# A change to a kernel

A Trainium2 kernel in Tile. Each change is traced through the code before it is run; then its result is given, and at the end why.

## The inputs

From the reference program:

~~~python
D_MODEL = 1024
BATCH = 1
SEQ = 512
DEPTH = 1
CHUNK = 64
Q_BLOCK = 128
D_A = D_MODEL // 2
N_A = 64
H_A = D_A // N_A
LORA_W = max(32, int(round(1.8 * D_A ** 0.5 / 32)) * 32)
LORA_A = max(32, int(round(1.8 * D_A ** 0.5 / 32)) * 32)
LORA_G = max(32, int(round(0.6 * D_A ** 0.8 / 32)) * 32)
LNX_EPS = 64e-5
D_B = D_MODEL // 2
HD_B = 64
H_B = D_B // HD_B
D_FF = ((8 * D_MODEL // 3 + 255) // 256) * 256
RMS_EPS = 1e-6
SHIFT_COLS = 3 * D_A + LORA_W + LORA_A + LORA_G
FOX_COLS = 3 * D_B + H_B
IN_COLS = SHIFT_COLS + FOX_COLS + 2 * D_MODEL
kernel_name = "rwkv7_fox_gated_macaron_block"
_drawn_inputs = setup_inputs
def setup_inputs(seed: int = 0) -> dict:
    key = jax.random.key(seed)
    ks = jax.random.split(key, 28)
    L = DEPTH
    f32 = jnp.float32
    def nrm(k, shape, scale):
        return jax.random.normal(k, shape, f32) * scale
    def gain(k, shape):
        return 1.0 + 0.05 * jax.random.normal(k, shape, f32)
    return {
        "x": nrm(ks[0], (BATCH, SEQ, D_MODEL), 1.0),
        "ffn1_norm": gain(ks[1], (L, D_MODEL)),
        "ffn1_w1": nrm(ks[2], (L, D_MODEL, D_FF), D_MODEL ** -0.5),
        "ffn1_w3": nrm(ks[3], (L, D_MODEL, D_FF), D_MODEL ** -0.5),
        "ffn1_w2": nrm(ks[4], (L, D_FF, D_MODEL), D_FF ** -0.5),
        "mix_norm": gain(ks[5], (L, D_MODEL)),
        "w_in": nrm(ks[6], (L, D_MODEL, IN_COLS), D_MODEL ** -0.5),
        "shift_mu": jax.random.uniform(ks[7], (L, SHIFT_COLS), f32),
        "rwkv_w0": jax.random.uniform(ks[8], (L, D_A), f32, -6.5, -1.5),
        "rwkv_w_up": nrm(ks[9], (L, LORA_W, D_A), 0.5 * LORA_W ** -0.5),
        "rwkv_a0": nrm(ks[10], (L, D_A), 0.1),
        "rwkv_a_up": nrm(ks[11], (L, LORA_A, D_A), LORA_A ** -0.5),
        "rwkv_g_up": nrm(ks[12], (L, LORA_G, D_A), LORA_G ** -0.5),
        "rwkv_k_k": 0.85 + 0.05 * jax.random.normal(ks[13], (L, D_A), f32),
        "rwkv_k_a": gain(ks[14], (L, D_A)),
        "rwkv_r_k": nrm(ks[15], (L, H_A, N_A), 0.1),
        "rwkv_lnx_g": gain(ks[16], (L, D_A)),
        "rwkv_lnx_b": nrm(ks[17], (L, D_A), 0.02),
        "rwkv_proj": nrm(ks[18], (L, D_A, D_MODEL), D_A ** -0.5),
        "fox_f_bias": 2.0 + 0.5 * jax.random.normal(ks[19], (L, H_B), f32),
        "fox_q_norm": gain(ks[20], (L, HD_B)),
        "fox_k_norm": gain(ks[21], (L, HD_B)),
        "fox_proj": nrm(ks[22], (L, D_B, D_MODEL), D_B ** -0.5),
        "w_out": nrm(ks[23], (L, D_MODEL, D_MODEL), D_MODEL ** -0.5),
        "ffn2_norm": gain(ks[24], (L, D_MODEL)),
        "ffn2_w1": nrm(ks[25], (L, D_MODEL, D_FF), D_MODEL ** -0.5),
        "ffn2_w3": nrm(ks[26], (L, D_MODEL, D_FF), D_MODEL ** -0.5),
        "ffn2_w2": nrm(ks[27], (L, D_FF, D_MODEL), D_FF ** -0.5),
        "final_norm": gain(jax.random.fold_in(key, 99), (D_MODEL,)),
    }
def setup_inputs(seed=0):
    import zlib
    import numpy as np
    out = dict(_drawn_inputs(seed))
    spreads = {}
    factors = {'rwkv_w_up': 8.0,
     'rwkv_a0': 5.371,
     'rwkv_k_k': 4.188,
     'rwkv_k_a': 3.855,
     'rwkv_lnx_g': 4.191,
     'rwkv_lnx_b': 8.0,
     'fox_q_norm': 7.86,
     'fox_k_norm': 8.0,
     'ffn2_norm': 3.047}
    for name, (base, spread) in spreads.items():
        noise = np.random.default_rng([zlib.crc32(name.encode()), seed]).standard_normal(out[name].shape)
        drawn = base * np.exp(spread * noise) if base else spread * noise
        out[name] = __import__('jax').numpy.asarray(drawn.astype(out[name].dtype))
    for name, factor in factors.items():
        out[name] = (out[name] * factor).astype(out[name].dtype)
    return out
~~~

## The kernel

This version passes the check below. Parts that the changes do not touch are left out, as marked.

~~~python
import math
from contextlib import ExitStack
import concourse.bass as bass
import concourse.tile as tile
from concourse import mybir
from concourse.masks import make_identity
from concourse._compat import with_exitstack
F32 = mybir.dt.float32
F32R = mybir.dt.float32r
BF16 = mybir.dt.bfloat16
AF = mybir.ActivationFunctionType
ALU = mybir.AluOpType
AX = mybir.AxisListType
PSUM = bass.MemoryType.PSUM
DRAM = bass.MemoryType.DRAM
P = 128
T = 512
D = 1024
KD = D // P
# ... lines 20 to 22 left out
NP = DA // P
C = 32
# ... lines 25 to 36 left out
COL_Q = COL_W + 160
COL_KF = COL_Q + 512
COL_VF = COL_KF + 512
COL_F = COL_VF + 512
COL_GA = COL_F + 8
COL_GB = COL_GA + D
@with_exitstack
def kernel_body(
# ... lines 45 to 47 left out
    rwkv_lnx_g, rwkv_lnx_b, rwkv_proj, fox_f_bias, fox_q_norm, fox_k_norm, fox_proj,
    w_out, ffn2_norm, ffn2_w1, ffn2_w3, ffn2_w2, final_norm, out,
):
    nc = tc.nc
    class Queued:
        def __init__(q, eng, on=True):
            q.eng, q.last, q.on = eng, None, on
        def __getattr__(q, name):
            do = getattr(q.eng, name)
            def call(*a, **kw):
                with tc.issue_after(q.last.ins) if q.last else ExitStack():
                    q.last = do(*a, **kw)
                return q.last
# ... lines 61 to 63 left out
    def written(on):
        for e in (dve, act, pe):
            e.on, e.last = on, None
    cp = ctx.enter_context(tc.tile_pool(name="cp", bufs=1))
    xp = ctx.enter_context(tc.tile_pool(name="xp", bufs=1))
# ... lines 69 to 71 left out
    pr = ctx.enter_context(tc.tile_pool(name="pr", bufs=3, space=PSUM))
    pf = ctx.enter_context(tc.tile_pool(name="pf", bufs=3, space=PSUM))
    dp = ctx.enter_context(tc.tile_pool(name="dp", bufs=1, space=DRAM))
    def bank(name, pool_=None):
        pool_ = pool_ or pm
        return pool_.tile([P, T], F32, tag="b", name=name)
# ... lines 78 to 86 left out
    bonesr = cp.tile([P, P], F32R, name="bonesr")
    bones = bonesr[:].bitcast(F32)
# ... lines 89 to 91 left out
    center = cp.tile([P, P], F32R, name="center")
    dve.scalar_tensor_tensor(center[:], bones, -1.0 / 64, ident[:], op0=ALU.mult, op1=ALU.add)
    epsr = cp.tile([P, 1], F32, name="epsr")
    dve.memset(epsr[:], RMS_EPS)
    epsl = cp.tile([P, 1], F32, name="epsl")
    dve.memset(epsl[:], LNX_EPS)
# ... lines 98 to 102 left out
    def load_raw(aps, kt, n):
        raw = wp.tile([P, kt, n], F32, tag="raw", name="raw", bufs=3)
        for c0, src in aps:
            loads.append(nc.sync.dma_start(raw[:, :, c0:c0 + src.shape[1]],
                                           src.rearrange("(k p) c -> p k c", p=P)))
        return raw
    def split_w(raw, kt, n, eng=None, hi_eng=None):
        hi = wp.tile([P, kt, n], F32R, tag="whi", name="whi", bufs=2)
        lo = wp.tile([P, kt, n], F32R, tag="wlo", name="wlo", bufs=2)
        (hi_eng or act).copy(hi[:], raw[:])
        (eng or dve).tensor_tensor(lo[:], raw[:], hi[:].bitcast(F32), op=ALU.subtract)
        return hi, lo
    def load_w(aps, kt, n, eng=None):
        return split_w(load_raw(aps, kt, n), kt, n, eng)
    def mm3(ps, whi, wlo, xhi, xlo, first, last, onto=False):
        pe.matmul(ps, whi, xhi, start=first, stop=False, skip_group_check=onto)
        pe.matmul(ps, whi, xlo, start=False, stop=False, skip_group_check=onto)
        return pe.matmul(ps, wlo, xhi, start=False, stop=last, skip_group_check=onto)
    def ln_act(out, in_, **kw):
# ... lines 122 to 131 stand in the diff
        cast = act.copy(dst_hi, src) if hi_eng == "act" else dve.tensor_copy(dst_hi, src)
        dve.tensor_tensor(dst_lo, src, dst_hi.bitcast(F32), op=ALU.subtract)
        return cast
    def f32(ap):
        return ap.bitcast(F32)
    edge = ctx.enter_context(tc.tile_pool(name="edge", bufs=1, side="right"))
    edge.tile([P, 48], F32, name="edge")
    xctx = ExitStack()
    rtp = xctx.enter_context(tc.tile_pool(name="xr1", bufs=1, side="right"))
    xQ = [rtp.tile([P, 4, T], F32, name=f"xT{c}") for c in range(KD // 4)]
    xT = [xQ[c // 4][:, c % 4] for c in range(KD)]
    pairs = {}
    def pair(n, c, turn=0):
        if c % 2 == 0:
            tag = f"x{n}{(c // 2 + turn) % 4}"
            pairs[n, c // 2] = xp.tile([P, 2, T], F32R, tag=tag, name=f"x{n}{c}")
        return pairs[n, c // 2][:, c % 2]
    class Norm:
        def __init__(s, gain, turn=0):
            s.hi, s.lo, s.gain, s.n, s.place = [None] * KD, [None] * KD, gain, 0, turn
            s.acc = None
            s.rstd = None
        def scale(s, c, eng=None, src=None):
            g = pc(s.gain + c)
            src = xT[c][:] if src is None else src
            hi, lo = pair("h", c, s.place), pair("l", c, s.place)
            if eng is act:
                high = act.activation(hi[:], src, AF.Copy, scale=g)
            else:
                high = dve.tensor_scalar(hi[:], src, g, None, op0=ALU.mult)
            low = dve.scalar_tensor_tensor(lo[:], src, g, hi[:].bitcast(F32),
                                           op0=ALU.mult, op1=ALU.subtract)
            s.hi[c], s.lo[c] = hi, lo
            return high, low
        def square(s, c, eng=None, src=None):
            src = xT[c][:] if src is None else src
            if s.n == 0:
                s.acc = xp.tile([P, T], F32, tag="acc", name="acc", bufs=2)
                act.activation(s.acc[:], src, AF.Square)
            else:
                sq = tmp("sq")
                act.activation(sq[:], src, AF.Square)
                if s.n < KD - 1:
                    s.tail = (eng or pool).tensor_tensor(s.acc[:], s.acc[:], sq[:], op=ALU.add)
                else:
                    s.last = sq
            s.n += 1
        def add(s, c):
            s.scale(c)
            s.square(c)
        def parts(s, a=act, v=dve):
            if s.last is not None:
                v.tensor_tensor(s.acc[:], s.acc[:], s.last[:], op=ALU.add)
            s.sum = tmp("shi", dt=F32R), tmp("slo", dt=F32R)
            a.copy(s.sum[0][:], s.acc[:])
            v.tensor_tensor(s.sum[1][:], s.acc[:], f32(s.sum[0][:]), op=ALU.subtract)
        def cols(s, ps, whi, wlo, m, holes=(), ks=range(KD), begin=True, end=True):
            mms = []
            for k in ks:
                with tc.issue_after(holes.pop(0).ins) if holes else ExitStack():
                    mms.append(mm3(ps, whi[:, k, 0:m], wlo[:, k, 0:m], s.hi[k][:], s.lo[k][:],
                                   begin and k == ks[0], end and k == ks[-1]))
            return mms
# ... lines 195 to 199 left out
    tc.keep_in_program_order(act.preload_act_table_set("natural_log_exp_and_others"))
    warm = bank("warm", pf)
    for _ in range(5):
        pe.matmul(warm[:, 0:P], ones, ones, start=True, stop=True)
    gtp = bank("gtp", pr)
# ... lines 205 to 207 left out
    with tc.tile_pool(name="x0", bufs=1) as x0:
# ... lines 209 to 212 left out
        fhi, flo = [[x0.tile([P, KD, P], F32R, name=f"fw{n}{i}") for i in range(2)] for n in ("hi", "lo")]
        first = [bank(f"f{i}") for i in range(2)]
# ... lines 215 to 225 left out
        def turn(c):
            xps[c] = bank("xtp", (pr, pf)[c % 2])
            for b in range(NB):
                qpe.transpose(xps[c][:, b * P:(b + 1) * P], xin[c][:, b, :], ident[:])
        def x_hi(c):
            nrm.hi[c] = pair("h", c)
            from_ = xps[c][:]
            if c % 2:
                qact.activation(nrm.hi[c][:], from_, AF.Copy, scale=pc(PAR_FFN1 + c))
            else:
                qdve.tensor_scalar(nrm.hi[c][:], from_, pc(PAR_FFN1 + c), None, op0=ALU.mult)
        def x_lo(c):
            nrm.lo[c] = pair("l", c)
            from_ = xps[c][:]
            qdve.scalar_tensor_tensor(nrm.lo[c][:], from_, pc(PAR_FFN1 + c), f32(nrm.hi[c][:]),
                                      op0=ALU.mult, op1=ALU.subtract)
        def x_copy(c):
            qact.copy(xT[c][:], xps[c][:])
        def w_hi(i, h):
            k = slice(*HEAD[h])
            qact.copy(fhi[i][:, k], fraw[i][:, k])
        def w_lo(i, h):
            k = slice(*HEAD[h])
            qdve.tensor_tensor(flo[i][:, k], fraw[i][:, k], f32(fhi[i][:, k]), op=ALU.subtract)
        def mul(i, c, which=(0, 1, 2)):
            for n in which:
                w_, x_ = ((fhi, nrm.hi), (fhi, nrm.lo), (flo, nrm.hi))[n]
                qpe.matmul(first[i][:], w_[i][:, c, :], x_[c][:], start=c == 0 and n == 0, stop=c == KD - 1 and n == 2)
        def square(c):
            if c == 0:
                nrm.acc = xp.tile([P, T], F32, tag="acc", name="acc", bufs=2)
                qact.activation(nrm.acc[:], xT[c][:], AF.Square)
            else:
                nrm.last = tmp("sq")
                qact.activation(nrm.last[:], xT[c][:], AF.Square)
        def add():
            qdve.tensor_tensor(nrm.acc[:], nrm.acc[:], nrm.last[:], op=ALU.add)
# ... lines 263 to 292 left out
        for c in range(2, KD):
# ... lines 294 to 303 left out
            elif c < 6:
                square(c - 2 if c == 2 else c - 3)
                if c > 2:
                    add()
            elif c == 6:
                second = [split_w(load_raw([(0, ffn1_w1[0][:, P:2 * P])], KD, P), KD, P, qdve, hi_eng=qact)]
# ... lines 310 to 314 left out
        for c in range(3, KD):
            square(c)
            add()
        nrm.last = None
        raw = load_raw([(0, ffn1_w3[0][:, P:2 * P])], KD, P)
        hi, lo = [wp.tile([P, KD, P], F32R, tag=tag, name=tag, bufs=2) for tag in ("whi", "wlo")]
        qact.copy(hi[:], raw[:])
        qdve.tensor_tensor(lo[:], raw[:], f32(hi[:]), op=ALU.subtract)
        nrm.parts(qact, qdve)
        second.append((hi, lo))
# ... lines 325 to 344 left out
        rows = xp.tile([PAR_N, P], F32, tag="rstd", name="rows")
# ... lines 346 to 367 left out
    KH, TH, LO, HI = KF // 2, T // 2, slice(0, D // 2), slice(D // 2, D)
    BLOCKS, EARLY = (KF - 2) // 4, 2
    class Seven:
# ... lines 371 to 378 left out
        def second(s, g):
            d = s.lo[g][:, :, TH:]
            dve.tensor_tensor(d, d, s.hi[g][:, :, TH:], op=ALU.subtract)
# ... lines 382 to 402 left out
        def load(s, n, g):
            r, c, more = PARTS[n]
            src = s.rows(r, g)[:, :, (LO, HI)[c]]
# ... lines 406 to 414 left out
        def out(s, ps, b, cols, by):
            o = s.O[b][:, cols]
            s.summed = dve.scalar_tensor_tensor(o, ps, by, o, op0=ALU.mult, op1=ALU.add)
# ... lines 418 to 420 left out
        def run(s):
            tc.keep_in_program_order(act.preload_act_table_set("natural_log_exp_and_others"))
            X, Y, Z, V = s.banks
            def mm(ps, n, i, k, fresh, cols=slice(0, T)):
                qh, ql = [t[:, k % 4, i * P:(i + 1) * P] for t in s.q[n % 2][k // 4]]
                wh, wl = [t[:, k % 2, cols] for t in s.slots[k // 2]]
# ... lines 427 to 491 left out
    class Wide:
# ... lines 493 to 519 left out
        def block(s, b, n, h):
            r, c, more = PARTS[n]
            k0, c0 = (4 * r + 2 * h) * P, (2 + 4 * b) * P
# ... lines 523 to 526 left out
        def add(s, to, b, n, h):
# ... lines 528 to 603 left out
        def turn(s, fs, half):
# ... lines 605 to 609 left out
            for f in fs:
                cols = slice(half * TH, (half + 1) * TH)
# ... lines 612 to 619 left out
        def finish(s, m):
# ... lines 621 to 633 left out
            def scaled(to, func):
                for i in range(2):
                    act.activation(to[i], X[i][:], func, scale=s.rc[:, i:i + 1])
# ... lines 637 to 665 left out
        def gate(s, m):
            b, n = s.order[m]
            if n == 6 and b >= EARLY:
                for t in s.p[b]:
                    act.activation(t, t, AF.Silu)
# ... lines 671 to 674 left out
        def gated(s, j):
            h, t = s.seven.hidden(j), s.sa[j]
            act.activation(t, t, AF.Silu)
            dve.tensor_tensor(h, h, t, op=ALU.mult)
        def unit(s, ps, w, ks=range(KD)):
# ... lines 680 to 688 left out
        def root(s):
# ... lines 690 to 692 left out
            nrm.rstd = xp.tile([P, T], F32, tag="rstd", name="rstd")
# ... lines 694 to 702 left out
        def blocks(s, pa, pb, more):
# ... lines 704 to 721 left out
            for m, (b, n) in enumerate(s.order):
                apart = n == 4 and (b < EARLY or b == end)
                early = m < 2 * EARLY
                ps = s.X[b % 2] if n in (0, 2, 3, 5) or early else s.X[(b + 1) % 2] if n == 6 or apart else s.Y[b % 2]
                onto = n in (2, 3, 5) or (n == 6 and early) or (n == 4 and not apart)
                last = m + 2 >= len(s.order)
                if last:
                    sv.slots += s.ring[2 * m % 4:2 * m % 4 + 2]
                for h in range(2):
                    wh, wl = s.ring[(2 * m + h) % 4]
# ... lines 732 to 776 left out
    mix = Norm(PAR_MIX, 2)
# ... lines 778 to 815 left out
        act.activation(rc, rc, AF.Ln, bias=epsr[:, 0:1], scale=1.0 / D)
        act.activation(rc, rc, AF.Exp, scale=-0.5)
# ... lines 818 to 821 left out
    def spread_root(dg, behind):
        ps = bank("rows", pr)
        with tc.issue_after(behind.ins):
            pe.matmul(ps[:], ones, dg[:], start=True, stop=True)
        mix.rstd = xp.tile([P, T], F32, tag="rstd", name="rstd")
# ... lines 827 to 836 left out
    with tc.tile_pool(name="hp", bufs=1) as hp:
# ... lines 838 to 845 left out
        pe.last, dve.last, act.last = qpe.last, qdve.last, qact.last
# ... lines 847 to 863 left out
    def win(c0, n=P):
        return [(0, W[:, c0:c0 + n])]
    nrm2 = Norm(PAR_FFN2)
    with ExitStack() as mx:
        rp = mx.enter_context(tc.tile_pool(name="rp", bufs=1))
        holes = []
# ... lines 870 to 894 left out
        mms = mix.cols(psa[0:72, :], *wa, 72, [seven1.turned] * 2, ks=(4, 5), end=False)
        tail(seven1, mms[-1])
        mms = mix.cols(psa[0:72, :], *wa, 72, [seven1.turned] * 2, ks=(6, 7), begin=False, end=False)
        mms = mix.cols(psg[0:96, :], *wg, 96, [mms[-1]] * 4, ks=range(4, KD), end=False)
        mms = mix.cols(psa[0:72, :], *wa, 72, [mms[-1]] * 4, ks=range(4), begin=False)
        mms = mix.cols(psg[0:96, :], *wg, 96, [mms[-1]] * 4, ks=range(4), begin=False)
# ... lines 901 to 919 left out
        lg = tmp("lg")
        lgsave = dp.tile([96, T], F32, name="lgsave")
        fz = la
        def normed(ps, rows=P):
            u = tmp("u")
            dve.tensor_tensor(u[0:rows, :], ps[0:rows, :], mix.rstd[0:rows, :], op=ALU.mult)
            return u
# ... lines 927 to 935 left out
        act.on, act.last = True, None
        ready[2 * DA] = load_w(win(2 * DA), KD, P)
        lw, lx = [codes[:, i] for i in range(2)]
        act.copy(lw[q0], la[q0, :])
        act.copy(lw[q2], la[q0, :])
        dve.tensor_tensor(lw[q1], la[q0, :], f32(lw[q0]), op=ALU.subtract)
        act.copy(lx[q1], la[q1, :])
        act.copy(lx[q0], la[q1, :])
        dve.tensor_tensor(lx[q2], la[q1, :], f32(lx[q1]), op=ALU.subtract)
# ... lines 945 to 948 left out
        for o, c0, mu in ((spare[2], DA, 4), (spare[3], 0, 0)):
            ps = bank("pk", pf)
            spread = mix.cols(ps[:], *ready.pop(c0), P)
            shifted(o, normed(ps), P, PAR_MU + mu)
        za = []
        for p in range(NP):
            za.append((zslots[2 * p], zslots[2 * p + 1]))
            for i, (w_, x_, par0, o) in enumerate(((uw, lw, PAR_W0, zslots[2 * p]), (ux, lx, PAR_A0, zslots[2 * p + 1]))):
                ps = bank("pz", (pr, pf)[i])
                with tc.issue_after(spread[2 * p + i].ins):
                    pe.matmul(ps[:], w_[0:96, p * P:(p + 1) * P], x_[0:96, :], start=True, stop=True)
                tc.keep_in_program_order(act.activation(o, ps[:], AF.Sigmoid, bias=pc(par0 + p)))
        logs = tc.keep_in_program_order(act.preload_act_table_set("natural_log_exp_and_others"))
        xctx.close()
        fctx = ExitStack()
        vtp = fctx.enter_context(tc.tile_pool(name="vtp", bufs=1, side="right"))
        pctx = ExitStack()
        t2 = pctx.enter_context(tc.tile_pool(name="t2", bufs=1, side="right"))
        cmask = t2.tile([P, T], F32, name="cmask")
# ... lines 968 to 972 left out
        V4 = rp.tile([P, NP, T], F32, name="V4", tag="V4")
        vs = [V4[:, p] for p in range(NP)]
# ... lines 975 to 977 left out
        def prep(name, p, n=T):
            if p % 2 == 0:
                return alt[name]
            t = t2.tile([P, n], F32, name=name, tag=name)
            return t[:]
        def work(name, dt=F32):
            late = name in ("kka", "rk", "bon")
            return t2.tile([P, T], dt, name=name, tag="sb" if late else "sa", bufs=3 if late else 5)
        def column(c0, p, o, mu):
            ps = bank("pk")
            mms = mix.cols(ps[:], *(ready.pop(c0 + p * P, None) or load_w(win(c0 + p * P), KD, P)), P)
            u = t2.tile([P, T], F32, name="u", tag="u", bufs=3)
            dve.tensor_tensor(u[:], ps[:], mix.rstd[:], op=ALU.mult)
            shifted(o, u, P, PAR_MU + mu + p)
            return mms
        gsave = dp.tile([2 * KD, P, T], F32, name="gsave")
        class Columns:
            def __init__(s, name, at):
                s.ps = bank(name)
                s.w = load_w(win(at), KD, P)
            def go(s, ks=range(KD), behind=()):
                s.mms = mix.cols(s.ps[:], *s.w, P, [behind] if behind else [], ks, ks[0] == 0, ks[-1] == KD - 1)
                return s.mms[-1]
        class Gate(Columns):
            def __init__(s, m):
                s.m = m
                super().__init__("pgt", COL_GA + m * P)
            def out(s, plain=False):
                g = xp.tile([P, T], F32, tag="acc", name="gs", bufs=2)
                if plain:
                    dve.tensor_copy(g[:], s.ps[:])
                elif s.m < NP:
                    dve.tensor_tensor(g[:], s.ps[:], mix.rstd[:], op=ALU.mult)
                else:
                    act.copy(g[:], s.ps[:])
                nc.gpsimd.dma_start(gsave[s.m], g[:])
        def plain_gate(m):
            gate = Gate(m)
            gate.go()
            gate.out()
            return gate.mms
        after = []
        def step(p):
            if p % 3 == 0:
                k, r = spare[2], spare[3]
            else:
                k, r = [t2.tile([P, T], F32, name=f"{n}{p}")[:] for n in "kr"]
            v = vs[p]
# ... lines 1026 to 1030 left out
            act.activation(kk[:], k[:], AF.Copy, scale=pc(PAR_KK + p))
            sq = work("ksq")
            act.activation(sq[:], kk[:], AF.Square)
            hi, lo = work("khi", F32R), work("klo", F32R)
            split(hi[:], lo[:], sq[:])
            t = work("kt")
            act.activation(t[:], a[:], AF.Identity, bias=nka[:, p:p + 1], scale=pc(PAR_KA + p))
            dve.scalar_tensor_tensor(k[:], t[:], 1.0, k[:], op0=ALU.add, op1=ALU.mult)
            with tc.issue_after(after[-1].ins) if after else ExitStack():
                dve.tensor_tensor_scan(cz[:], cmask[:], cz[:], initial=0.0, op0=ALU.mult, op1=ALU.add)
# ... lines 1041 to 1043 left out
            with tc.issue_after(logs.ins):
                act.activation(Pi[:], cz[:], AF.Exp, scale=DEC)
                act.activation(Pp[:, :, 1:C + 1], ch(cz), AF.Exp, scale=-DEC)
            pool.tensor_copy(PC[:, p, :], Pp[:, :, C])
            after.append(dve.tensor_tensor(BK[:, :, 1, :], ch(k), ch(Pi), op=ALU.mult))
            mms = column(0, p, r, 0) if p else spread
            ps = bank("pn", pf)
            with tc.issue_after(mms[2].ins):
                pe.matmul(ps[:], bonesr[:], hi[:], start=True, stop=False)
                pe.matmul(ps[:], bonesr[:], lo[:], start=False, stop=True)
            rn = work("krn")
            act.activation(rn[:], ps[:], AF.Relu, bias=tiny[:, 1:2])
            with tc.issue_after(logs.ins):
                act.activation(rn[:], rn[:], AF.Ln, bias=tiny[:, 0:1])
            act.activation(rn[:], rn[:], AF.Exp, scale=-0.5)
            dve.tensor_tensor(kk[:], kk[:], rn[:], op=ALU.mult)
# ... lines 1060 to 1070 left out
            mms = plain_gate(p)
            gps = [pr.tile([P, 8, 2, C], F32, tag="b", name="gp") for _ in range(2)]
            for a_ in range(2):
                with tc.issue_after(mms[5].ins):
# ... lines 1075 to 1096 left out
            ps = bank("pn", pr)
            hi, lo = work("rhi", F32R), work("rlo", F32R)
            split(hi[:], lo[:], rk[:])
            with tc.issue_after(gm.ins):
                pe.matmul(ps[:], bonesr[:], hi[:], start=True, stop=False)
                pe.matmul(ps[:], bonesr[:], lo[:], start=False, stop=True)
            bon = work("bon")
            dve.tensor_tensor(bon[:], ps[:], v[:], op=ALU.mult)
            act.activation(bon[:], bon[:], AF.Identity, bias=pc(PAR_LB + p))
# ... lines 1106 to 1109 left out
        t2 = fctx.enter_context(tc.tile_pool(name="fx", bufs=1, side="right"))
# ... lines 1111 to 1113 left out
        TT = t2.tile([P, 2 * T], F32, tag="pt", name="TT")
# ... lines 1115 to 1117 left out
        prod = t2.tile([P, C * C // 4], F32, name="prod", tag="tr", bufs=2)
        for t in range(C - 1):
            n, m = t + 1, C - 1 - t
            pv = prod[:, 0:n * m].rearrange("p (a b) -> p a b", b=m)
            dve.tensor_tensor(pv, TT[:, 0:n, t:t + 1].broadcast_to([P, n, m]),
                              Lu[:, t, n:C].unsqueeze(1).broadcast_to([P, n, m]), op=ALU.mult)
            inv = dve.tensor_tensor(TT[:, 0:n, n:C], TT[:, 0:n, n:C], pv, op=ALU.add)
        tw = nc.scalar.dma_start(Td[:], TT)
        Tb = Tall[:].rearrange("p (a c t) -> p a c t", a=2, c=NC)
        tv = Td[:].rearrange("(q i u) s t -> q i s u t", q=2, i=2)
        for i in range(2):
            for q in range(2):
                o = i * 64 + q * C
                nc.gpsimd.dma_start(
                    Tb[o:o + C].rearrange("p a c t -> p (a c) t")[:, :, q * C:(q + 1) * C], tv[q, i])
        def heads():
            return [(p, q) for p in range(NP) for q in range(2)]
        def half(q):
# ... lines 1136 to 1150 stand in the diff
                c0, s.par0 = ((COL_Q, PAR_Q), (COL_KF, PAR_K))[n]
                s.o = t2.tile([P, T], F32, name=f"qk{c0}{p}", tag=f"qk{c0}{p}")
                s.at = c0 + p * P
            def weights(s):
                super().__init__("pq", s.at)
            def load(s, holes=()):
                s.weights()
                mix.cols(s.ps[:], *s.w, P, holes)
            def out(s):
                dve.tensor_tensor(s.o[:], s.ps[:], mix.rstd[:], op=ALU.mult)
            def high(s):
                s.hi = s.part(0) if s.part else tmp("shi", dt=F32R)
                act.copy(s.hi[:], s.sq[:])
            def square(s):
                s.sq = tmp("qsq")
                act.activation(s.sq[:], s.o[:], AF.Square)
            def sum(s, behind=None):
                lo = s.part(1) if s.part else tmp("slo", dt=F32R)
                dve.tensor_tensor(lo[:], s.sq[:], f32(s.hi[:]), op=ALU.subtract)
                s.ps = bank("pq2", pf)
                with tc.issue_after(behind.ins) if behind else ExitStack():
                    for i, part in enumerate((s.hi, lo)):
                        last = pe.matmul(s.ps[:], bonesr[:], part[:], start=i == 0, stop=i == 1)
                return last
            def log(s):
                s.rn = tmp("qrn")
                act.activation(s.rn[:], s.ps[:], AF.Ln, bias=epsr[:, 0:1], scale=1.0 / 64)
            def root(s):
                qks["last"] = act.activation(s.rn[:], s.rn[:], AF.Exp, scale=-0.5)
            def scale(s):
                dve.scalar_tensor_tensor(s.o[:], s.o[:], pc(s.par0), s.rn[:], op0=ALU.mult, op1=ALU.mult)
# ... lines 1182 to 1185 left out
        def load_qk(p, holes=()):
            rows = [Rows(p, n) for n in range(2)]
            for r in rows:
                r.load(holes)
# ... lines 1190 to 1192 left out
            for r in rows:
                each([r], "log", "root", "scale")
            qks[p] = [r.o for r in rows]
        qks = {}
        vw = [load_w([(0, W[k0 * P:(k0 + 2) * P, COL_VF:COL_VF + 512])], 2, 512, dve) for k0 in range(0, KD, 2)]
        vt = []
        vps = [bank(f"pv{b}", q_) for b, q_ in zip(range(NB), (pm, pm, pf, pf))]
        for kg, (wh, wl) in enumerate(vw):
            for b in range(NB):
                bs = slice(b * P, (b + 1) * P)
                for k in range(2):
                    kk = kg * 2 + k
                    mm3(vps[b][:], mix.hi[kk][:, bs], mix.lo[kk][:, bs], wh[:, k, :], wl[:, k, :],
                        kk == 0, kk == KD - 1)
        for b in range(NB):
            o = vtp.tile([P, T], F32, name=f"vt{b}", tag=f"vt{b}")
            act.activation(o[:], vps[b][:], AF.Copy, scale=rc[:, b:b + 1])
            vt.append(o)
# ... lines 1211 to 1213 left out
        nf = t2.tile([P, T], F32, name="nf", tag="tr", bufs=2)
        act.activation(nf[FR, :], fz[FR, :], AF.Abs)
        act.activation(nf[FR, :], nf[FR, :], AF.Exp, scale=-1.0)
        act.activation(nf[FR, :], nf[FR, :], AF.Ln, bias=onec[FR, 0:1])
        klc = [t2.tile([P, T], F32R, name=f"klc{q}", tag=f"klc{q}") for q in range(2)]
# ... lines 1219 to 1222 left out
        for r in (a0, b0):
            r.load()
            act.copy(r.o[:], r.ps[:])
        a1.load()
        b1.weights()
        at = b1.go(range(2))
        written(True)
        dve.last, pe.last = inv, at
        for r in (a0, b0):
            dve.tensor_tensor(r.o[:], r.o[:], mix.rstd[:], op=ALU.mult)
        dve.scalar_tensor_tensor(nf[FR, :], fz[FR, :], 0.0, nf[FR, :], op0=ALU.min, op1=ALU.subtract)
# ... lines 1234 to 1236 left out
        dve.tensor_tensor_scan(fz[FR, :], ones[FR, 0:1].broadcast_to([8, T]), nf[FR, :], initial=0.0, op0=ALU.mult, op1=ALU.subtract)
# ... lines 1238 to 1250 left out
        a0.scale()
        each((b0,), "log", "root", "scale")
# ... lines 1253 to 1255 left out
        a1.scale()
        b1.high()
        rooted = act.last
        at = ahead.go(range(7))
        gate_out, ahead = ahead.out, ahead.go(range(7, KD), b1.sum(at))
        for q in range(2):
            o = (1 - q) * 64
            dve.tensor_tensor(klc[q][o + 32:o + 40, :], fz[FR, :], f32(klc[0][FR, :]), op=ALU.subtract)
        each((b1,), "log", "root")
        gate_out(True)
        last = dve.last
        written(False)
        with tc.issue_after(last.ins):
            b1.scale()
        for p in range(2):
            qks[p] = [r.o for r in rows[2 * p:2 * p + 2]]
# ... lines 1272 to 1280 left out
        def stage(c, behind=None):
            late = ExitStack()
            if behind:
                late.enter_context(tc.issue_after(behind.ins))
            vp = pr.tile([P, NP, 2, 64], F32, tag="b", name="vp")
            for p in range(NP):
                pe.transpose(vp[0:64, p].rearrange("p a b -> p (a b)"), vs[p][:, c * C:(c + 2) * C], ident[:])
            bp = pr.tile([P, NP, 2, 64], F32, tag="b", name="bp")
# ... lines 1289 to 1292 left out
            for j in range(2):
                Rj, Dj = Rs[(c + j) % 4], Ds[(c + j) % 4]
                for q in range(2):
                    o = 32 + (1 - q) * 64
                    act.copy(Rj[o:o + 32, :, q, :], vp[j * C:(j + 1) * C, :, q, :])
                    act.copy(Dj[half(1 - q), :, q, :], bp[half(j), :, q, :])
        stage(0)
        read = []
        for c in range(NC):
            R, Rn, Dt = Rs[c % 4], Rs[(c + 1) % 4], Ds[c % 4]
            cs = slice(c * C, (c + 1) * C)
            xps = pr.tile([P, 2, 64], F32, tag="b", name="xps")
            for p, q in heads()[::-1]:
                o = (p // 2) * 64 + q * C
                with tc.issue_after(ahead.ins):
# ... lines 1308 to 1310 left out
            read.append(dve.tensor_copy(Xs[:], xps[:]))
            ups = pr.tile([P, 2, 64], F32, tag="b", name="ups")
            for p in range(NP):
                h = half(p // 2)
                hu = pe.matmul(ups[h, p % 2, :], Tb[h, p % 2, c, :], Xs[h, p % 2, :], start=True, stop=True)
            for i in range(2):
                act.copy(R[64:96, 2 * i:2 * i + 2, 0, :], ups[64 * i:64 * i + 32])
                act.copy(R[0:32, 2 * i:2 * i + 2, 1, :], ups[64 * i + 32:64 * i + 64])
            if c + 1 < NC:
                sps = pr.tile([P, NP, 64], F32, tag="b", name="sps")
                for p, q in heads()[::-1]:
                    hs = pe.matmul(sps[half(q), p, :], Dt[:, p, q, :], R[:, p, q, :], start=True, stop=True)
            yps = pr.tile([P, NP, C], F32, tag="b", name="yps")
            for p, q in heads()[::-1]:
                with tc.issue_after(hs.ins):
                    hy = pe.matmul(yps[half(q), p, :], R[:, p, q, :], G[p][q][:, c, 1, :], start=True, stop=True)
            if c + 1 < NC:
                for q in range(2):
                    dve.tensor_tensor(Rn[half(q), :, q, :], sps[half(q)],
                                      PC[half(q), :, c:c + 1].broadcast_to([64, NP, 64]), op=ALU.mult)
# ... lines 1331 to 1337 stand in the diff
        qb = [rp.tile([P, T], F32R, name="qb0", tag="la"), t2.tile([P, T], F32R, name="qb1", tag="qb1")]
        for p in range(NP):
            qp, kp = qks[p]
            qa = [t2.tile([P, T], F32R, tag=f"qa{q}", name=f"qa{q}") for q in range(2)]
            kb = [t2.tile([P, T], F32R, tag=f"kb{q}", name=f"kb{q}") for q in range(2)]
            for q in range(2):
                h_, g_ = half(q), half(1 - q)
                h = 2 * p + q
                with tc.issue_after(rooted.ins):
                    act.copy(qa[q][h_, :], qp[h_, :])
                    act.copy(qb[q][h_, :], qp[h_, :])
                behind = ExitStack()
                if q:
                    behind.enter_context(tc.issue_after(read[AHEAD[p]].ins))
                    if p:
                        behind.enter_context(tc.issue_after(copied[-2].ins))
                dve.tensor_copy(kb[q][h_, :], kp[h_, :])
                dve.tensor_copy(kb[q][g_, :], kp[h_, :])
                dve.tensor_copy(qb[q][g_, :], sel[g_, h:h + 1].broadcast_to([64, T]))
                if not q:
                    behind.enter_context(tc.issue_after(read[AHEAD[p]].ins))
                dve.tensor_tensor(klc[q][h_, :], kp[h_, :], f32(kb[q][h_, :]), op=ALU.subtract)
                dve.tensor_tensor(qa[q][g_, :], qp[h_, :], f32(qa[q][h_, :]), op=ALU.subtract)
                behind.close()
            mx_ = [tp.tile([P, 2 * NB], F32, tag=f"mx{q}", name=f"mx{q}", bufs=2) for q in range(2)]
            for i, bl in enumerate(((0, 1), (2,), (3,))):
                at = {b: sum(c + 1 for c in bl[:j]) * P for j, b in enumerate(bl)}
                w = sum(b + 1 for b in bl) * P
                lps, trs = [], []
                for q in range(2):
                    lp = pf.tile([P, T], F32, tag="b", name="lp")
                    lps.append(lp)
# ... lines 1370 to 1375 left out
                for q in range(2):
                    pt, mx = pts[:, q], mx_[q]
                    for b in bl:
# ... lines 1379 to 1381 left out
                        act.activation(pt[:, at[b]:at[b] + n], l, AF.Exp, bias=mb, accum_out=mx[:, NB + b:NB + b + 1])
# ... lines 1383 to 1386 left out
                        dve.tensor_scalar(v, v, mx[:, NB + b:NB + b + 1], None, op0=ALU.mult)
                for q in range(2):
                    tpp = lps[q]
                    for k in range(w // P):
                        pe.transpose(tpp[:, k * P:(k + 1) * P], pts[:, q, k * P:(k + 1) * P], ident[:])
                    tr = t2.tile([P, T], F32, tag="tr", name="tr", bufs=2)
                    act.copy(tr[:, 0:w], tpp[:, 0:w])
                    trs.append(tr)
                av = lps[1]
                for j, b in enumerate(bl):
                    for k in range(b + 1):
                        o = at[b] + k * P
                        for q in range(2):
                            h = 2 * p + q
                            pe.matmul(av[half(q), j * P:(j + 1) * P], vt[k][:, h * 64:(h + 1) * 64],
                                      trs[q][:, o:o + P], start=k == 0, stop=k == b)
                copied.append(dve.tensor_copy(qp[:, bl[0] * P:(bl[-1] + 1) * P], av[:, 0:len(bl) * P]))
# ... lines 1404 to 1464 stand in the diff
            nc.gpsimd.dma_start(slot[m], gsave[m])
            if NP <= m < NP + 3:
                with tc.issue_after(read[-1].ins):
                    dve.tensor_tensor(slot[m], slot[m], mix.rstd[:], op=ALU.mult)
        def late_tanh(m, behind):
            if m < NP + 3:
                with tc.issue_after(behind.ins):
                    act.activation(slot[m], slot[m], AF.Tanh, scale=0.5)
        for m in range(3):
            late_tanh(m, parted)
        rtp = ctx.enter_context(tc.tile_pool(name="xr2", bufs=1, side="right"))
        xS = [rtp.tile([P, 4, T], F32, name=f"xS{c}") for c in range(KD // 4)]
        xT[:] = [xS[c // 4][:, c % 4] for c in range(KD)]
        for c in range(KD):
            nc.gpsimd.dma_start(xT[c][:], xsave[c])
        ms = []
        ml = [sp.tile([P, NP, T], F32R, name="ml0", tag="Tall"), rp.tile([P, NP, T], F32R, name="ml1", tag="V4")]
        ml = [t[:, p] for t in ml for p in range(NP)]
        mh = [h[:, i] for h in [duo(f"G{p}{q}", f"mh{p}{q}", F32R) for p in (2, 3) for q in range(2)] for i in range(2)]
        for m in range(KD):
            g = slot[m]
            ps = proj(m, rwkv_proj, ya)
            dve.scalar_tensor_tensor(g, g, 1.0, ps[:], op0=ALU.add, op1=ALU.mult)
            dve.tensor_tensor(g, g, gslot[m], op=ALU.add)
            ms.append((mh[m], ml[m]))
            late_tanh(m + 3, split(*ms[m], g))
        for m in range(KD):
            wh, wl = load_w([(0, w_out[0][:, m * P:(m + 1) * P])], KD, P)
            ps = bank("pw")
            with tc.issue_after(done.ins) if m else ExitStack():
                for k in range(KD):
                    done = mm3(ps[:], wh[:, k, :], wl[:, k, :], ms[k][0], ms[k][1], k == 0, k == KD - 1)
            dve.scalar_tensor_tensor(xT[m][:], ps[:], 0.5, xT[m][:], op0=ALU.mult, op1=ALU.add)
            nrm2.add(m)
        sctx.close()
    class Last(Seven):
        PARTED = (slice(0, TH), slice(TH, T))
        def part(s, b, cols):
            s.power(b, cols, s.wide.small[0])
            nr = s.wide.small[2]
            dve.tensor_scalar(nr[:, b:b + 1], s.wide.small[0][:, b:b + 1], 1.0 / D, RMS_EPS, op0=ALU.mult, op1=ALU.add)
            o = s.O[b][:, cols]
            dve.tensor_tensor(o, o, s.fg[:, cols], op=ALU.mult)
        def whole(s, b, cols, other):
            rest, nr, r = s.wide.small[1:4]
            s.power(b, cols, rest)
            r, o, o2 = r[:, b:b + 1], s.O[b][:, cols], s.O[b][:, other]
            act.activation(r, rest[:, b:b + 1], AF.Ln, bias=nr[:, b:b + 1], scale=1.0 / D)
            act.activation(r, r, AF.Exp, scale=-0.5)
            act.activation(o2, o2, AF.Copy, scale=r)
            bs = slice(b * P, (b + 1) * P)
            nc.scalar.dma_start(out[0, bs, other], o2)
            def scaled():
                dve.scalar_tensor_tensor(o, o, r, s.fg[:, cols], op0=ALU.mult, op1=ALU.mult)
                nc.sync.dma_start(out[0, bs, cols], o)
            return scaled
# ... lines 1521 to 1529 left out
        def finished(s, i, cols):
            if i == 0:
                s.scaled = s.whole(i, LO, HI)
                return
            b, (rest, nr, r) = slice(i, i + 1), s.wide.small[1:4]
            if cols == s.parts[1]:
                rest = s.wide.small[0]
                with tc.issue_after(s.summed.ins):
                    s.scaled()
            s.power(i, cols, rest)
            if cols == s.parts[0]:
                dve.tensor_scalar(nr[:, b], rest[:, b], 1.0 / D, nr[:, b], op0=ALU.mult, op1=ALU.add)
                return
            act.activation(r[:, b], rest[:, b], AF.Ln, bias=nr[:, b], scale=1.0 / D)
            act.activation(r[:, b], r[:, b], AF.Exp, scale=-0.5)
            for j, queue in enumerate((nc.sync, nc.scalar)):
# ... lines 1546 to 1548 left out
                act.activation(o2, o2, AF.Copy, scale=r[:, b])
# ... lines 1550 to 1552 left out
    with tc.tile_pool(name="hp", bufs=1) as hp:
        hp.tile([P, 96], F32, name="lead")
        wide = Wide(hp, Last, nrm2, ffn2_w1[0], ffn2_w3[0], ffn2_w2[0], xS, osave)
        def tokens(m):
            ps = bank("ot", pf)
# ... lines 1558 to 1560 left out
            act.copy(o, ps[:])
# ... lines 1562 to 1565 left out
        ps = [bank("pa"), bank("pb", pr)]
        wide.ssum = bank("ssum", pr)
        written(True)
        ws = [split_w(raws[0], KD, P)]
        nrm2.parts()
        ws.append(split_w(raws[1], KD, P))
        act.preload_act_table_set("natural_log_exp_and_others")
        wide.unit(ps[0], ws[0])
        ws.append(split_w(raws[2], KD, P))
# ... lines 1575 to 1585 left out
        pa, pb = bank("pa", pr), bank("pb", pf)
        ws.append(split_w(raws[3], KD, P))
# ... lines 1588 to 1596 left out
_INS = ['x', 'ffn1_norm', 'ffn1_w1', 'ffn1_w3', 'ffn1_w2', 'mix_norm', 'w_in', 'shift_mu',
        'rwkv_w0', 'rwkv_w_up', 'rwkv_a0', 'rwkv_a_up', 'rwkv_g_up', 'rwkv_k_k', 'rwkv_k_a', 'rwkv_r_k',
        'rwkv_lnx_g', 'rwkv_lnx_b', 'rwkv_proj', 'fox_f_bias', 'fox_q_norm', 'fox_k_norm', 'fox_proj',
        'w_out', 'ffn2_norm', 'ffn2_w1', 'ffn2_w3', 'ffn2_w2', 'final_norm']
def kernel(**inputs):
# ... lines 1602 to 1606 left out
    for name in _INS:
        a = np.ascontiguousarray(inputs[name])
        arrays[f"in_{name}_dram"] = a
        args.append(nc.dram_tensor(f"in_{name}_dram", a.shape, mybir.dt.from_np(a.dtype), kind="ExternalInput").ap())
# ... lines 1611 to 1615 left out
~~~

## The check

Each version is built for the chip and then run in the instruction-level simulator with its race detector on. The run must end, and the outputs must be finite and agree with the reference within bounds. A version can fail by a data race, a semaphore race, a deadlock, NaN or inf, wrong values, a read of memory that it has not written, or a refusal by the build. The simulator fills memory that was never written with NaN and refuses most reads of bytes that still belong to an earlier tile. Tile gives a tile its slot at its first write; tiles of one tag take their slots in the order in which the code first writes them, while other ready work may be reordered; a deadlock over slots is found when the kernel is built.

## Change 1, to the kernel above

~~~diff
--- before.py
+++ after.py
@@ -122,10 +122,13 @@
         pre = act.preload_act_table_set("natural_log_exp_and_others")
         tc.keep_in_program_order(pre)
         tc.keep_in_program_order(act.activation(out, in_, AF.Ln, **kw))
-    def exact(ps, mat, src):
+    def parts_of(src):
         hi, lo = tmp("shi", dt=F32R), tmp("slo", dt=F32R)
         act.copy(hi[:], src)
         dve.tensor_tensor(lo[:], src, hi[:].bitcast(F32), op=ALU.subtract)
+        return hi, lo
+    def exact(ps, mat, src, parts=None):
+        hi, lo = parts or parts_of(src)
         pe.matmul(ps, mat[:], hi[:], start=True, stop=False)
         pe.matmul(ps, mat[:], lo[:], start=False, stop=True)
     def split(dst_hi, dst_lo, src, hi_eng="act"):
@@ -1136,15 +1139,20 @@
             return slice(q * 64, (q + 1) * 64)
         def gate(c0, m, g):
             ps = bank("pgt")
-            mix.cols(ps[:], *load_w(win(c0 + m * P), KD, P), P, holes)
-            dve.tensor_tensor(g, ps[:], mix.rstd[:], op=ALU.mult)
-            with tc.issue_after(qks["last"].ins):
-                qks["tanh"] = act.activation(g, g, AF.Tanh, scale=0.5)
+            mms = mix.cols(ps[:], *load_w(win(c0 + m * P), KD, P), P, holes)
+            def out():
+                dve.tensor_tensor(g, ps[:], mix.rstd[:], op=ALU.mult)
+                with tc.issue_after(qks["last"].ins):
+                    act.activation(g, g, AF.Tanh, scale=0.5)
+            return mms[-1], out
         def early(n):
             m = n + NP + 3
             g = xp.tile([P, T], F32, tag="acc", name="gs", bufs=2)
-            gate(COL_GA, m, g[:])
-            nc.sync.dma_start(gsave[m], g[:])
+            mm, scaled = gate(COL_GA, m, g[:])
+            def out():
+                scaled()
+                nc.sync.dma_start(gsave[m], g[:])
+            return mm, out
         class Rows(Columns):
             def __init__(s, p, n):
                 s.part = (lambda i: t2.tile([P, T], F32R, name=f"{'hl'[i]}{n}", tag=f"{('qa', 'kb')[n]}{i}")) if p < 2 else None
@@ -1331,7 +1339,7 @@
             holes += [hx, hx, hu, hu, hy, hy] + [hy] * (c >= NC // 2)
             if c % 2 == 0 and c + 2 < NC:
                 stage(c + 2, hy)
-            act.copy(V4[:, :, cs], yps[:])
+            filled = act.copy(V4[:, :, cs], yps[:])
         AHEAD = (1, 6, 9, 12)
         yb, copied = [], []
         pts = t2.tile([P, 2, T], F32, tag="pt", name="pts")
@@ -1404,61 +1412,106 @@
                 if p == 0 and i < 2:
                     load_qk(i + 2, holes)
                 elif 3 * p + i < 3 * NP - 1:
-                    early(3 * p - 2 + i)
+                    gate_mm, gate_out = early(3 * p - 2 + i)
+                    if 3 * p + i < 3 * NP - 2:
+                        gate_out()
             yb.append(qp)
-        def proj(m, wt, y):
-            wh, wl = load_w([(0, wt[0][:, m * P:(m + 1) * P])], NP, P)
+        def part_y(p, home):
+            l = t2.tile([P, T], F32R, name=f"yl{p}", tag=f"qk{COL_KF}{p}")
+            split(home[:], l[:], yb[p][:])
+            return home[:], l[:]
+        ybs = [part_y(p, t2.tile([P, T], F32R, name=f"yh{p}", tag=("qa0", "qa1", "kb0")[p])) for p in range(NP - 1)]
+        def proj_w(m, wt):
+            return load_w([(0, wt[0][:, m * P:(m + 1) * P])], NP, P)
+        def proj(m, wt, y, w=None):
+            wh, wl = w or proj_w(m, wt)
             ps = bank("ppj")
             for k in range(NP):
                 mm3(ps[:], wh[:, k, :], wl[:, k, :], y[k][0], y[k][1], k == 0, k == NP - 1)
             return ps
         def halves(tiles):
             return [t[:, i * 8:(i + 1) * 8].rearrange("p c a t -> p (c a t)") for t in tiles for i in range(2)]
-        with tc.issue_after(qks["tanh"].ins):
-            logs = act.preload_act_table_set("natural_log_exp_and_others")
         gslot = halves([g for gg in G for g in gg])
         tslot = [Tall[:, i * T:(i + 1) * T] for i in range(4)]
         ya = [duo(f"BK{p}", f"ya{p}", F32R) for p in range(NP)]
         ya = [[t[:, i] for i in range(2)] for t in ya]
-        gup = gslot[10]
+        gup, lg, bons = gslot[10], gslot[11], gslot[12:16]
         nc.sync.dma_start(gup[0:96, :], rwkv_g_up[0])
-        lg = gslot[11]
         nc.sync.dma_start(lg[0:96, :], lgsave[:])
-        bons = gslot[12:16]
         for p in range(NP):
             nc.sync.dma_start(bons[p], bsave[p])
-        for p in range(NP):
-            y = vs[p]
-            yc = bank("yc", pr)
-            if p < 2:
-                pe.matmul(yc[:], f32(center[:]), y, start=True, stop=True)
+        for m in range(KD - 1):
+            nc.gpsimd.dma_start(gslot[m], gsave[KD + m])
+        ybs.append(part_y(NP - 1, vtp.tile([P, T], F32R, name="yh3", tag="vt3")))
+        fws = [proj_w(0, fox_proj)]
+        ycs, sqs, pgs, pus, parts = [None] * NP, [None] * NP, [None] * NP, [None] * NP, {}
+        gl = [t2.tile([P, T], F32R, name=f"gl{i}", tag=tag) for i, tag in enumerate(("kb1", "klc0", "klc1", "qb1"))]
+        def first(p):
+            ycs[p] = bank("yc", pr)
+            if p < NP - 1:
+                pe.matmul(ycs[p][:], f32(center[:]), vs[p], start=True, stop=True)
             else:
-                exact(yc[:], center, y)
-            sq = gslot[8 + p % 2]
-            act.activation(sq, yc[:], AF.Square)
-            ps = bank("pg", pf)
-            exact(ps[:], bonesr, sq)
+                exact(ycs[p][:], center, None, parts["y"])
+        def squared(p):
+            sqs[p] = gslot[8 + p % 2]
+            act.activation(sqs[p], ycs[p][:], AF.Square)
+        def second(p):
+            pgs[p] = bank("pg", pf)
+            exact(pgs[p][:], bonesr, None, parts[p])
+            pus[p] = bank("pg", pf)
+            mm = [(gl[0], gl[2]), (gl[0], gl[3]), (gl[1], gl[2])]
+            for i, (g_, l_) in enumerate(mm):
+                pe.matmul(pus[p][:], g_[0:96, p * P:(p + 1) * P], l_[0:96, :], start=i == 0, stop=i == 2)
+        def logs(p):
             rn = tslot[p]
-            with tc.issue_after(logs.ins):
-                act.activation(rn, ps[:], AF.Ln, bias=epsl[:, 0:1], scale=1.0 / 64)
-                act.activation(rn, rn, AF.Exp, scale=-0.5)
-            dve.tensor_tensor(y, yc[:], rn, op=ALU.mult)
+            act.activation(rn, pgs[p][:], AF.Ln, bias=epsl[:, 0:1], scale=1.0 / 64)
+            act.activation(rn, rn, AF.Exp, scale=-0.5)
+        def normed(p):
+            rn, y = tslot[p], vs[p]
+            dve.tensor_tensor(y, ycs[p][:], rn, op=ALU.mult)
             dve.scalar_tensor_tensor(y, y, pc(PAR_LG + p), bons[p], op0=ALU.mult, op1=ALU.add)
-            ps = bank("pg", pf)
-            pe.matmul(ps[:], gup[0:96, p * P:(p + 1) * P], lg[0:96, :], start=True, stop=True)
-            dve.tensor_tensor(y, y, ps[:], op=ALU.mult)
-            parted = split(*ya[p], y)
-        ybs = []
-        for p in range(NP):
-            o = vtp.tile([P, T], F32R, name=f"yh{p}", tag=f"vt{p}")
-            l = t2.tile([P, T], F32R, name=f"yl{p}", tag=f"qk{COL_KF}{p}")
-            split(o[:], l[:], yb[p][:])
-            ybs.append((o[:], l[:]))
+            dve.tensor_tensor(y, y, pus[p][:], op=ALU.mult)
+            return split(*ya[p], y)
+        def gated(m, ps):
+            dve.scalar_tensor_tensor(gslot[m], gslot[m], 1.0, ps[:], op0=ALU.add, op1=ALU.mult)
+        def weights():
+            fws.append(proj_w(len(fws), fox_proj))
+        written(True)
+        pe.last, act.last, dve.last = gate_mm, filled, copied[-1]
+        weights()
+        gate_out()
+        nc.gpsimd.dma_start(gslot[KD - 1], gsave[2 * KD - 1])
+        for p in range(3):
+            first(p)
+        squared(0)
+        parts[0] = parts_of(sqs[0])
+        squared(1)
+        parts[1] = parts_of(sqs[1])
+        ps = proj(0, fox_proj, ybs, fws[0])
+        act.preload_act_table_set("natural_log_exp_and_others")
+        for i, src in enumerate((gup, lg)):
+            act.copy(gl[2 * i][0:96, :], src[0:96, :])
+            dve.tensor_tensor(gl[2 * i + 1][0:96, :], src[0:96, :], f32(gl[2 * i][0:96, :]), op=ALU.subtract)
         for m in range(KD):
-            g = gslot[m]
-            nc.gpsimd.dma_start(g, gsave[KD + m])
-            ps = proj(m, fox_proj, ybs)
-            dve.scalar_tensor_tensor(g, g, 1.0, ps[:], op0=ALU.add, op1=ALU.mult)
+            if m < NP:
+                second(m)
+            if m + 2 < KD:
+                weights()
+            gated(m, ps)
+            if m < NP:
+                logs(m)
+                if m == 0:
+                    parts["y"] = parts_of(vs[3])
+                    squared(2)
+                if m and m + 1 < NP:
+                    parts[m + 1] = parts_of(sqs[m + 1])
+                parted = normed(m)
+            if m + 1 < KD:
+                ps = proj(m + 1, fox_proj, ybs, fws[m + 1])
+            if m == 1:
+                first(3)
+                squared(3)
+        written(False)
         fctx.close()
         slot = [h[:, i] for h in [duo(f"RD{p}", f"ga{p}") for p in range(NP)] for i in range(2)]
         for m in range(KD):
~~~

### Trace

1. The hunks in order.
   - `exact` is divided into `parts_of` (tags shi, slo) and two matmuls.
   - `gate` and `early` return the last matmul and a deferred `out`; `qks["tanh"]` goes.
   - `filled` names the V4 copy.
   - The last `gate_out` is held back; `yh0..2` move to tags qa0, qa1, kb0, and `yh3` keeps vt3.
   - `proj` takes ready weights.
   - The gup/lg product becomes three F32R matmuls over `gl` (tags kb1, klc0, klc1, qb1).
   - The per-head loop and the `fox_proj` loop are interleaved with dve, act and pe queued by `written(True)`. Banks used: pr for `yc`, pf for `pg`/`pus`, pm for `ppj`.

2. Does every gate reach `gsave` before it is read? With NP = 4, `early(3 * p - 2 + i)` gives m = n + 7. The first trip is p=0, i=2: n=0, m=7. The last is p=3, i=1: 3p+i = 10 < 11, n=8, m=15. The inner test `< 3 * NP - 2` is 10 < 10, false, so only m=15 is deferred. `for m in range(KD - 1)` loads gsave[8..14], all stored by then. `gate_out()` stores gsave[15], and the next line loads it into gslot[7]. Write precedes read in the text, so Tile draws the edge.

3. Could the deferred gate lose its bank or its `acc` slot? Its pgt bank is one of pm's rotating banks. The next pm bank is proj(0)'s, written after `gate_out()` in the text. Its `gs` tile is first written in `gate_out`, after every earlier acc tile. The closure binds its own `ps`, `g` and `m`, because each call has its own frame. It closes.

4. Who owns the slots of `yh` and `gl`? qa0, qa1, kb0 and kb1 belonged to the p=3 operands, klc0/klc1 to the `klc` list and qb1 to `qb[1]`. Their readers are the logit matmuls and the splits above. All are written before the new tiles' first writes, and no later line names the old tiles. Shapes are [P, T] F32R, the same bytes, so t2 does not grow. `yl{p}` takes the K tile's tag; `yb[p]` is `qp`, the Q tile, so they are distinct. `vt3` is last read by `av`, before `yh3`.

5. gslot indices: gates 0..7, squares 8 and 9, gup 10, lg 11, bons 12..15. squared(2) rewrites gslot[8] at m=0, after `parts[0]` was taken before the loop. squared(3) rewrites gslot[9] at the end of m=1, after `parts[1]`. No value is overwritten before its read.

6. The gl products. i=0 fills gl[0] (hi) and gl[1] (lo) from gup; i=1 fills gl[2] and gl[3] from lg. The pairs (0,2), (0,3), (1,2) are hi·hi, hi·lo and lo·hi, with start only on the first and stop only on the last. Rows 0:96 are written and rows 0:96 are read, so the rest of the tile is never touched. The omitted lo·lo term is the one `mm3` omits as well.

7. The pr ring has 3 slots. first(0), first(1) and first(2) fill it. first(3) comes at the end of m=1 and needs ycs[0] free. Its readers are squared(0) and the multiply in normed(0), at m=0. The queue order agrees.

8. The pf ring has 3 slots.
   - m=0: pgs[0] in slot 0, pus[0] in slot 1.
   - m=1: slots 2 and 0; slot 0 was read by the Ln of logs(0).
   - m=2: slots 1 and 2; the readers were normed(0) and logs(1).
   - m=3: slots 0 and 1; the readers were normed(1) and logs(2).

   Every reader stands earlier in the text. Each group has a bank to itself, so one start flag cannot clear another group's written bits, which the Trainium skill's PSUM page describes as bank-wide.

9. Weights have bufs=2 on whi and wlo. fws[0] and fws[1] are made before the loop. At trip m, `weights()` makes fws[m+2] in the slot of fws[m], whose proj(m) was issued at the end of the prior trip, or before the loop for m=0. m=5 makes fws[7]; m=6 and m=7 make none. proj(m+1) reads fws[m+1], and proj(7) at m=6 reads fws[7]. The ppj bank of proj(m+1) follows gated(m-1). This closes with no wait on later work.

10. The tags shi and slo: how many pairs are live? `parts[0]` and `parts[1]` both precede second(0). Then "y" follows second(0), parts[2] follows second(1), and parts[3] follows second(2), with first(3) having consumed "y" at m=1. Two pairs are enough throughout. With one, the copy for `parts[1]` would wait on second(0), which waits on `gl[...]`, queued behind that same copy: a deadlock. `tmp` is on left-out lines, so its depth is not shown. The printed code gives no evidence of a failure, but the dependence is real.

11. Can the queued heads tie a knot with unqueued work? `pe.last = gate_mm` precedes the p=3, i=2 transposes and `av` matmuls, so first(0) may run ahead of them. It needs only V4 and pr slots, and those matmuls use pf. `dve.last = copied[-1]` waits for `av`, which needs no queued instruction. `act.last = filled` is older. Fws[0], part_y and the DMAs are unqueued and depend only on earlier text. Every added edge points forward, so no cycle forms from them.

12. The removed order edges: `issue_after(qks["tanh"].ins)` and `issue_after(logs.ins)` ordered table use. Now `act.preload_act_table_set` stands in the act queue after gate_out's Tanh and before logs(0). The skill's ScalarE page says a compiler pass puts a load before every activation that needs one, so a stray unqueued Exp keeps its values too.

13. The data chain: parts_of(vs[3]) is at m=0, before normed(3) overwrites vs[3] at m=3; first(p) reads vs[p] before normed(p). normed(p) reads ycs, tslot, bons and pus, all written by then. `parted` ends as the cast of head 3, which late_tanh uses. Each gated(m) takes the `ps` of proj(m).

14. Rebound names: `first`, `second`, `logs` and `normed` replace earlier objects in the same scope. The printed users (`mul`, `second.append((hi, lo))`, `step`, `shifted(o, normed(ps)...)`) have executed already. Nothing printed later reads `logs.ins` or `qks["tanh"]`.

15. Weighing: all data, banks and indices close. The riskiest new access is the write of `parts[1]` while `parts[0]` is still unread. Its slot depends on the unseen depth of `tmp`; from there on, the placing of "y", parts[2] and parts[3] after second(0), second(1) and second(2) closes it for two slots. The forecast is a pass, with a slot deadlock as the remaining risk.

Verdict before the run: it passes the check (chance of passing: 77 in 100).

### Result

The version passed the check.

## Why change 1 passed

A near version produced NaN or inf:

~~~text
NonfiniteError: gsave_2817 has 65536 nan elements, 100%
~~~

From that version to this one:

~~~diff
--- before.py
+++ after.py
@@ -1441,5 +1441,5 @@
         for p in range(NP):
             nc.sync.dma_start(bons[p], bsave[p])
-        for m in range(KD):
+        for m in range(KD - 1):
             nc.gpsimd.dma_start(gslot[m], gsave[KD + m])
         ybs.append(part_y(NP - 1, vtp.tile([P, T], F32R, name="yh3", tag="vt3")))
@@ -1481,4 +1481,5 @@
         weights()
         gate_out()
+        nc.gpsimd.dma_start(gslot[KD - 1], gsave[2 * KD - 1])
         for p in range(3):
             first(p)
~~~

The easiest place to break was the held-back gate. `early(3 * p - 2 + i)` gives m = n + 7. The last call, p=3 and i=1, makes m=15, and `if 3 * p + i < 3 * NP - 2` is 10 < 10, so its `gate_out()` is not called there. Its multiply, Tanh and store to `gsave[15]` come only after `written(True)`. This version's bulk load, `for m in range(KD - 1)`, therefore stops at `gsave[14]`, and the load `nc.gpsimd.dma_start(gslot[KD - 1], gsave[2 * KD - 1])` stands directly after `gate_out()`, so Tile orders it behind the store.

The near version's loop ran to `KD` and lacked that later load. `gslot[7]` was read from `gsave[15]` before any line had stored it. For accesses to the same slice Tile follows program order, so the read had no earlier write to wait for, and the store merely came after it. The message fits: 65536 elements is 128 × 512, one `[P, T]` slice of `gsave`, all NaN, as memory never written is filled. It gives no index, but slice 15 is the one the differing lines move.

The rule is that, outside loops, Tile by itself makes a read wait for a write only if that write is already traced. It comes from the language's dependency tracking and the code's order; the message confirms the unwritten read.

On a chip. No chip run of this version is shown, and a pass in the simulator leaves that open.

The trace in hindsight. The forecast was right. Step 2 decided it: it ran the calls to m=15, found that store deferred, and placed the load of `gsave[15]` after `gate_out()`, exactly what the near version lacks. One claim in step 10 is false. The last readers of `parts[0]` are the two `exact` matmuls on `pgs[0]`. They stand in the pe queue ahead of the `gl` matmuls and need no `gl` tile, so with one pair the copy for `parts[1]` would wait on them without the deadlock that the step describes. The other steps hold. Recounted: loads 8 to 14 then 15, the pf ring order 0,1 / 2,0 / 1,2 / 0,1, and `fws[7]` made at m=5 all hold. Step 10 left the depth of `tmp` open because its lines are left out; the pass shows the build found no slot deadlock there. Step 9's remark on the ppj bank also rests on the unprinted pm depth, and the pass settles that too. Step 15 ranked `parts[1]` as riskiest, while the near failure lay at step 2's place.

To carry over. When a change defers the store of one slice of a DRAM scratch tensor, list the slices each load covers and check that the deferred slice is loaded after its store in program order, since, outside loops, Tile by itself makes no edge to a write traced later.
